# A change to a kernel

A Trainium2 kernel in Tile. Each change is traced through the code before it is run; then its result is given, and at the end why.

## The inputs

From the reference program:

~~~python
D_MODEL = 1024
BATCH = 1
SEQ = 4096
DEPTH = 1
HEAD_DIM = 64
ATTN_WIDTH = D_MODEL // 2
N_ATTN_HEADS = ATTN_WIDTH // HEAD_DIM
SG_WIDTH = D_MODEL // 2
SG_GROUP_DIM = 64
N_SG_GROUPS = SG_WIDTH // SG_GROUP_DIM
SG_CHUNK = 128
MEM_WIDTH = D_MODEL // 2
N_MEM_HEADS = 4
MEM_HEAD_DIM = MEM_WIDTH // N_MEM_HEADS
N_MEM = 256
D_MIX = ATTN_WIDTH + SG_WIDTH + MEM_WIDTH
IN_WIDTHS = (ATTN_WIDTH, ATTN_WIDTH, ATTN_WIDTH, ATTN_WIDTH,
             2 * SG_WIDTH, SG_WIDTH,
             MEM_WIDTH, MEM_WIDTH)
IN_WIDTH = sum(IN_WIDTHS)
DILATED_CONFIGS = ((128, 1), (512, 4), (2048, 16))
BAND_BLOCK = 64
N_REL_BUCKETS = 32
REL_MAX_DISTANCE = 1024
EPS = 1e-6
NEG_BIG = -1e30
kernel_name = "hybrid_dilated_sgu_memory_layer"
_first_inputs = setup_inputs
_narrow_inputs = setup_inputs
~~~

The reference program's inputs, by name, type and shape:

~~~text
x: float32 [1, 4096, 1024]
mem: float32 [1, 256, 1024]
norm_g: float32 [1, 1024]
mem_norm_g: float32 [1, 1024]
w_in: float32 [1, 1024, 4608]
sg_ln_g: float32 [1, 512]
sg_ln_b: float32 [1, 512]
sg_w: float32 [1, 8, 128, 128]
sg_b: float32 [1, 8, 128]
w_mem_kv: float32 [1, 1024, 1024]
w_out: float32 [1, 1536, 1024]
rel_bias: float32 [32, 8]
final_norm_g: float32 [1024]
~~~

## The kernel

This version passes the check below. Parts that the changes do not touch are left out, as marked.

~~~python
import math
from contextlib import ExitStack
import numpy as np
import concourse.bass as bass
import concourse.tile as tile
from concourse import mybir
from concourse.masks import make_identity
F32 = mybir.dt.float32
F32R = mybir.dt.float32r
AF = mybir.ActivationFunctionType
ALU = mybir.AluOpType
AX = mybir.AxisListType
PSUM = bass.MemoryType.PSUM
DRAM = bass.MemoryType.DRAM
S = 4096
D = 1024
KT = 8
P = 128
TT = 512
NT = S // TT
NR = 16
NI = 256
HI = 128
NH = 8
HD = 64
CFG = (1, 4, 16)
EPS = 1e-6
NEG = -1e30
RL = 384
def f(ap):
    return ap.bitcast(F32)
def sig(t, r4):
    return t.rearrange("p (u a b i) -> p a u i b", a=4, b=4, i=4)[:, r4]
def nat(t, r4):
    return t.rearrange("p (u i b a) -> p a u i b", a=4, b=4, i=4)[:, r4]
class Builder:
    def __init__(self, ctx, tc, a):
        self.ctx, self.tc, self.nc, self.a = ctx, tc, tc.nc, a
        nc = self.nc
        self.const = ctx.enter_context(tc.tile_pool(name="const", bufs=1))
        self.dram = ctx.enter_context(tc.tile_pool(name="dram", bufs=1, space=DRAM))
        c = self.const
        self.ident = c.tile([P, P], F32, name="ident")
        make_identity(nc, self.ident)
        self.mhalf = c.tile([P, 8], F32, name="mhalf")
        nc.gpsimd.memset(self.mhalf, -1.0)
        nc.scalar.activation(self.mhalf, self.mhalf, AF.Copy, scale=0.5)
        self.g_in = c.tile([P, KT], F32, name="g_in")
        nc.sync.dma_start(self.g_in, a["norm_gT"])
        self.g_q = c.tile([P, KT], F32, name="g_q")
        nc.vector.tensor_scalar_mul(self.g_q, self.g_in, HD ** -0.5)
        self.g_mem = c.tile([P, KT], F32, name="g_mem")
        nc.sync.dma_start(self.g_mem, a["mem_norm_gT"])
        self.rs_x = c.tile([P, S // P], F32, name="rs_x")
        self.rs_m = c.tile([P, 2], F32, name="rs_m")
        def dt(name, shape):
            t = self.dram.tile(shape, F32, name=name)
            setattr(self, name, t)
        dt("qH", [512, S])
        dt("qL", [512, S])
        dt("kH", [512, S])
        dt("kL", [512, S])
        dt("v1", [S, NH * 2 * HD])
        dt("v4", [S, NH * 2 * HD])
        dt("vF", [S, NH * HD])
        dt("rD", [1, S])
        dt("rM", [1, 256])
        dt("ysg", [S, 512])
        dt("ymT", [512, S])
        dt("GT", [512, S])
        dt("oH", [512, S])
        dt("oL", [512, S])
        dt("lD", [NH, S])
        dt("iD", [NH, S])
        dt("rowD", [3, NH, RL])
        dt("tabD", [NH, P, 3 * 256])
    def after(self, inst, prev):
        if prev is not None:
            self.tc.add_manual_dep(inst.ins, prev.ins.name, mybir.DependencyInfo(mybir.DependencyClass.NoSync, mybir.DependencyReason.DATA),
                                   reason="order")
    def rsqrt(self, out, ss, n, pool):
        nc = self.nc
        w = ss.shape[1]
        t = pool.tile([P, 8], F32, name="rsq_t", tag="rsq_t", bufs=2)
        nc.vector.tensor_scalar(t[:, :w], ss, 1.0 / n, EPS, ALU.mult, ALU.add)
        nc.gpsimd.tensor_tensor(out, t[:, :w], self.mhalf[:, :w], ALU.pow)
    def bias_tables(self, p, pp):
        nc, a = self.nc, self.a
        rb = p.tile([33, NH], F32, name="rb", bufs=1)
        nc.sync.dma_start(rb[:32], a["rel_bias"])
        nc.gpsimd.memset(rb[32:33], NEG)
        for c in range(3):
            oh = p.tile([33, RL], F32, name="oh", bufs=2)
            nc.sync.dma_start(oh, a["onehot"][:, c, :])
            yield
            ps = pp.tile([P, 512], F32, name="btps", tag="misc", bufs=1)
            nc.tensor.matmul(ps[:NH, :RL], rb, oh, start=True, stop=True)
            rows = p.tile([NH, RL], F32, name="rows", bufs=2)
# ... lines 99 to 101 left out
        for i in range(3 * NH + 2):
            yield
            if i < 3 * NH:
                c, h = divmod(i, NH)
                raws[i] = p.tile([P, 256], F32, name="btraw", bufs=3)
                src = self.rowD[c, h]
                nc.sync.dma_start(raws[i], bass.AP(src.tensor, src.offset, [[1, P], [1, 256]]))
            if i >= 2:
                c, h = divmod(i - 2, NH)
                nr = NR // CFG[c]
                tab = p.tile([P, 256], F32, name="bttab", bufs=2)
# ... lines 113 to 123 left out
    def load_w_kt(self, i, src, g, kt):
        nc = self.nc
        pool = self.px if i == 0 else self.pw
        raw = self.px.tile([P, 512], F32, name="raw", tag="raw", bufs=5)
        nc.sync.dma_start(raw, src[kt * P:(kt + 1) * P, :])
        h = pool.tile([P, 512], F32R, name="wh", tag="wh%d" % i, bufs=8)
        lo = pool.tile([P, 512], F32R, name="wl", tag="wl%d" % i, bufs=8)
        nc.scalar.activation(h, raw, AF.Copy, scale=g[:, kt:kt + 1])
        nc.vector.scalar_tensor_tensor(lo, raw, g[:, kt:kt + 1], f(h), ALU.mult, ALU.subtract)
        return h, lo
    def load_w(self, i, src, g):
        hl = [self.load_w_kt(i, src, g, kt) for kt in range(KT)]
        return [x[0] for x in hl], [x[1] for x in hl]
    def w_in(self, c):
        return self.a["w_in"][:, c:c + 512]
    def load_x_kt(self, src, kt, n=TT):
        nc = self.nc
        raw = self.px.tile([P, 512], F32, name="raw", tag="raw", bufs=5)
        nc.sync.dma_start(raw[:, :n], src[kt * P:(kt + 1) * P, :])
        h = self.px.tile([P, TT], F32R, name="xh", tag="xh", bufs=10)
        lo = self.px.tile([P, TT], F32R, name="xl", tag="xl", bufs=10)
        nc.scalar.copy(h[:, :n], raw[:, :n])
        nc.vector.tensor_sub(lo[:, :n], raw[:, :n], f(h[:, :n]))
        return h, lo
    def load_x(self, src, n=TT):
        hl = [self.load_x_kt(src, kt, n) for kt in range(KT)]
        return [x[0] for x in hl], [x[1] for x in hl]
    def mm3(self, out, pairs):
        nc = self.nc
        n = len(pairs)
        for i, ((lh, ll), (rh, rl)) in enumerate(pairs):
            nc.tensor.matmul(out, lh, rh, start=i == 0, stop=False)
            nc.tensor.matmul(out, lh, rl, start=False, stop=False)
            nc.tensor.matmul(out, ll, rh, start=False, stop=i == n - 1)
    def proj_T(self, ps, W, X, cb, n=TT):
        c = slice(cb * P, (cb + 1) * P)
        self.mm3(ps[:, :n], [((W[0][k][:, c], W[1][k][:, c]), (X[0][k][:, :n], X[1][k][:, :n])) for k in range(KT)])
    def proj_N(self, ps, W, X, st):
        c = slice(st * P, (st + 1) * P)
        self.mm3(ps, [((X[0][k][:, c], X[1][k][:, c]), (W[0][k], W[1][k])) for k in range(KT)])
    def split(self, pool, src, shape, tag, bufs, scale=None):
        nc = self.nc
        h = pool.tile(shape, F32R, name=tag + "h", tag=tag + "h", bufs=bufs)
        lo = pool.tile(shape, F32R, name=tag + "l", tag=tag + "l", bufs=bufs)
        nc.scalar.copy(h, src)
        nc.vector.tensor_sub(lo, src, f(h))
        return h, lo
    def proj_T_outer(self, pss, W, X, cbs, mid=None):
        for k in range(KT):
            for ps, cb in zip(pss, cbs):
                c = slice(cb * P, (cb + 1) * P)
                for i, (l, r) in enumerate(((W[0][k][:, c], X[0][k]), (W[0][k][:, c], X[1][k]), (W[1][k][:, c], X[0][k]))):
                    self.nc.tensor.matmul(ps, l, r, start=k == 0 and i == 0, stop=k == KT - 1 and i == 2,
                                          skip_group_check=True)
    def pass_a(self):
        nc, tc, a = self.nc, self.tc, self.a
        with tc.tile_pool(name="pa", bufs=2, reuse_waits="tile") as p, \
                tc.tile_pool(name="ppa", bufs=2, space=PSUM, reuse_waits="tile") as pp:
            def acc():
                return pp.tile([P, 512], F32, name="acc", tag="acc", bufs=7)
            def values(T, X, rs):
                for j in range(4):
                    ps = acc()
                    self.proj_N(ps, self.Wv, X, j)
                    t = p.tile([P, TT], F32, name="t")
                    nc.vector.tensor_scalar_mul(t, ps, rs[:, j:j + 1])
                    vt = p.tile([P, NH, 2, HD], F32R, name="vt")
                    tv = t.rearrange("p (h e) -> p h e", e=HD)
                    nc.scalar.copy(vt[:, :, 0, :], tv)
                    nc.vector.tensor_sub(vt[:, :, 1, :], tv, f(vt[:, :, 0, :]))
                    tok = slice(T * TT + j * P, T * TT + (j + 1) * P)
                    vv = f(vt).rearrange("p h s e -> p (h s e)")
                    nc.sync.dma_start(self.v1[tok, :], vv)
                    for u in range(2):
                        U = 8 * T + 2 * j + u
# ... lines 199 to 201 left out
                        nc.sync.dma_start(bass.AP(self.vF.tensor, self.vF.offset + U * 4 * 512,
                                                  [[NI * 512, 16], [512, 4], [1, 512]]), t[hp])
            def mem_rstd():
                ss = p.tile([P, 4], F32, name="ss")
                for j in range(2):
                    self.sumsq(p, ss, j, a["mem"][j * P:(j + 1) * P, :])
                self.rsqrt(self.rs_m, ss[:, :2], D, p)
            bt = self.bias_tables(p, pp)
            for T in range(NT):
# ... lines 211 to 215 left out
                else:
                    X = self.load_x(xs)
                ss = p.tile([P, 4], F32, name="ss")
# ... lines 219 to 227 left out
                rsb = self.bcast(p, pp.tile([P, 512], F32, name="pr", tag="misc", bufs=1), rs, 4)
# ... lines 229 to 232 left out
                rsn = p.tile([1, TT], F32, name="rsn")
# ... lines 234 to 239 left out
                for W, done, dh, dl in ((Wq, pq, self.qH, self.qL), (Wk, pk, self.kH, self.kL)):
                    for cb in range(4):
# ... lines 242 to 246 left out
                        t = p.tile([P, TT], F32, name="t")
# ... lines 248 to 262 left out
    def sumsq(self, p, ss, j, src):
        xn = p.tile([P, D], F32, name="xn")
        self.nc.sync.dma_start(xn, src)
        self.nc.scalar.activation(xn, xn, AF.Square, accum_out=ss[:, j:j + 1])
    def bcast(self, p, pr, rs, n):
        for j in range(n):
            self.nc.tensor.matmul(pr[:, j * P:(j + 1) * P], rs[:, j:j + 1].broadcast_to([P, P]), self.ident,
                                  start=True, stop=True)
        rsb = p.tile([P, TT], F32, name="rsb", bufs=2)
        self.nc.scalar.copy(rsb[:, :n * P], pr[:, :n * P])
        return rsb
    def pass_b(self):
        nc, tc, a = self.nc, self.tc, self.a
        w_in = a["w_in"]
        with tc.tile_pool(name="pb", bufs=1, reuse_waits="tile") as p, tc.tile_pool(name="ppb", bufs=2, space=PSUM, reuse_waits="tile") as pp:
            rsn = p.tile([P, S // P], F32, name="rsn")
            nc.sync.dma_start(rsn, self.rD.rearrange("a (c p) -> p (a c)", p=P), allow_slow_non_contiguous=True)
            raw = p.tile([P, 8, P], F32, name="sgraw", tag="u")
            nc.sync.dma_start(raw, a["sg_wT"])
            sw = self.split(p, raw, [P, 8, P], "sgw", 1)
            sgb = p.tile([P, 8], F32, name="sgb")
            nc.sync.dma_start(sgb, a["sg_bT"])
            lng = p.tile([P, 512], F32, name="lng")
            nc.sync.dma_start(lng, a["sg_ln_g"].broadcast_to([P, 512]))
            lnb = p.tile([P, 512], F32, name="lnb")
            nc.sync.dma_start(lnb, a["sg_ln_b"].broadcast_to([P, 512]))
            W = {0: self.Wvv}
            for T in range(NT):
                X = self.load_x(a["xT"][:, T * TT:(T + 1) * TT])
                vvh = p.tile([P, 4, 512], F32R, name="vvh")
                vvl = p.tile([P, 4, 512], F32R, name="vvl")
                u = p.tile([P, 4, 512], F32, name="u", tag="u")
                for j in range(4):
                    rs = rsn[:, 4 * T + j:4 * T + j + 1]
                    ps = pp.tile([P, 512], F32, name="acc", tag="acc", bufs=4)
                    self.proj_N(ps, W[0], X, j)
                    t = p.tile([P, 512], F32, name="t", tag="t1", bufs=3)
                    nc.scalar.activation(t, ps, AF.Gelu_apprx_tanh, scale=rs)
                    st = p.tile([P, 6], F32, name="st", bufs=2)
                    nc.vector.bn_stats(st, t)
                    mv = p.tile([P, 2], F32, name="mv", bufs=2)
                    nc.vector.bn_aggr(mv, st)
                    rv = p.tile([P, 1], F32, name="rv", bufs=2)
# ... lines 306 to 315 left out
                for j in range(4):
                    rs = rsn[:, 4 * T + j:4 * T + j + 1]
                    ps = pp.tile([P, 512], F32, name="acc", tag="acc", bufs=4)
                    self.proj_N(ps, W[1], X, j)
                    nc.scalar.activation(u[:, j, :], ps, AF.Gelu_apprx_tanh, scale=rs)
                for j in range(4):
                    rs = rsn[:, 4 * T + j:4 * T + j + 1]
                    ps = pp.tile([P, 512], F32, name="acc", tag="acc", bufs=4)
                    self.proj_N(ps, W[2], X, j)
                    t = p.tile([P, 512], F32, name="t", tag="t1", bufs=3)
                    nc.scalar.activation(t, ps, AF.Silu, scale=rs)
                    nc.vector.tensor_mul(u[:, j, :], u[:, j, :], t)
                for g in range(8):
                    if g % 2 == 0:
                        pm = pp.tile([P, 2, 256], F32, name="pm", bufs=2)
# ... lines 331 to 335 left out
    def pass_c(self, env):
        nc, tc, a = self.nc, self.tc, self.a
        sc = 128 ** -0.5
        with tc.tile_pool(name="pc", bufs=1, reuse_waits="tile") as p, \
                tc.tile_pool(name="ppc", bufs=2, space=PSUM, reuse_waits="tile") as pp:
            kmh = p.tile([P, 4, 256], F32R, name="kmh")
            kml = p.tile([P, 4, 256], F32R, name="kml")
            vmh = p.tile([P, 2, 512], F32R, name="vmh")
            vml = p.tile([P, 2, 512], F32R, name="vml")
            def block(W, X, cb, rsb):
                ps = pp.tile([P, 512], F32, name="acc", tag="acc", bufs=3)
                self.proj_T(ps, W, X, cb)
                t = p.tile([P, TT], F32, name="t", bufs=2)
                nc.vector.tensor_mul(t, ps, rsb)
                return t
            def scores(m, q):
                prs = []
                for s2 in range(2):
                    ps = pp.tile([P, 2, 256], F32, name="s", tag="s", bufs=2)
# ... lines 355 to 357 left out
                    mx = p.tile([P, 2], F32, name="mx", bufs=2)
                    nc.vector.tensor_reduce(mx, ps, AX.X, ALU.max)
                    nc.vector.tensor_scalar_mul(mx, mx, -sc)
                    pr = p.tile([P, 2, 256], F32, name="pr", bufs=3)
                    l = p.tile([P, 2], F32, name="l", bufs=2)
# ... lines 363 to 366 left out
                    for e in range(2):
                        nc.vector.tensor_scalar_mul(pr[:, e, :], pr[:, e, :], l[:, e:e + 1])
                    prs.append(pr)
                return prs
            def transposes(prs):
                pts = []
                for mt in range(2):
                    pt = pp.tile([P, 512], F32, name="pt", tag="pt", bufs=2)
                    for s in range(4):
                        nc.tensor.transpose(pt[:, s * P:(s + 1) * P], prs[s // 2][:, s % 2, mt * P:(mt + 1) * P], self.ident)
                    pts.append(self.split(p, pt, [P, 512], "pt", 2))
                return pts
            def values(m, pts, sil, ts_):
                rows = slice(m * P, (m + 1) * P)
                om = pp.tile([P, 512], F32, name="om", bufs=1)
                self.mm3(om, [((vmh[:, mt, rows], vml[:, mt, rows]), pts[mt]) for mt in range(2)])
                y = p.tile([P, TT], F32, name="y", bufs=2)
                nc.vector.tensor_mul(y, om, sil)
                nc.sync.dma_start(self.ymT[rows, ts_], y)
            def acc(m=0):
                return pp.tile([P, 512], F32, name="acc", tag="acc", bufs=3)
            X = self.load_x(a["memT"], 256)
# ... lines 389 to 398 left out
            W = self.load_w(0, a["w_kv"][:, 512:1024], self.g_mem)
            rsb = self.bcast(p, acc(), rs, 2)
            for m in range(4):
                t = p.tile([P, TT], F32, name="t", bufs=2)
# ... lines 403 to 405 left out
            for j in range(2):
                ps = acc()
                self.proj_N(ps, W, X, j)
                t = p.tile([P, TT], F32, name="t", bufs=2)
# ... lines 410 to 414 left out
            for T in range(NT):
                ts_ = slice(T * TT, (T + 1) * TT)
                X = self.load_x(a["xT"][:, ts_])
                rsb = p.tile([P, TT], F32, name="rsb", bufs=2)
                nc.sync.dma_start(rsb, self.rD[:, ts_].broadcast_to([P, TT]))
                for m in range(4):
# ... lines 421 to 425 left out
                    sil = p.tile([P, TT], F32, name="sil", bufs=3)
# ... lines 427 to 438 left out
    def pass_g(self, env):
        nc, a = self.nc, self.a
        X = self.load_x(a["xT"][:, :TT])
        for T in range(NT):
            ts_ = slice(T * TT, (T + 1) * TT)
            p, hl = None, []
            for m in range(4):
                if p is not env["p"]:
                    p = env["p"]
                    rsb = p.tile([P, TT], F32, name="rsb", bufs=2)
# ... lines 449 to 466 left out
                if T < NT - 1 and m >= 2:
                    for kt in ((0, 1), range(2, KT))[m - 2]:
                        hl.append(self.load_x_kt(a["xT"][:, (T + 1) * TT:(T + 2) * TT], kt))
                t = p.tile([P, TT], F32, name="t", bufs=env["t"])
                nc.vector.tensor_mul(t, ps, rsb)
# ... lines 472 to 474 left out
            X = [x[0] for x in hl], [x[1] for x in hl]
    def attention(self, gates, env, right):
        nc, tc, a = self.nc, self.tc, self.a
        LAG = 5
        units = [(h, half) for h in range(NH) for half in range(2)]
        with tc.tile_pool(name="te", bufs=1, reuse_waits="tile") as te, \
                tc.tile_pool(name="atp", bufs=2, space=PSUM, reuse_waits="tile") as pp, \
                tc.tile_pool(name="atd", bufs=2, space=DRAM) as pd, ExitStack() as late, ExitStack() as mid:
# ... lines 483 to 485 left out
            def groups(half):
                out = []
                for c, d in enumerate(CFG):
                    nr = NR // d
                    w = P // nr
                    for g in range(4):
                        blks = []
                        for jj in range(4):
# ... lines 494 to 497 left out
                            else:
                                cls, J = 4 * g + jj, half
                            nu = 2 * NI // w
                            u0, u1 = max(0, 2 * J - 1), min(nu, 2 * J + 3)
                            r0 = cls if c < 2 else g + 4 * jj
                            blks.append(dict(cls=cls, J=J, u0=u0, u1=u1, o=u0 - (2 * J - 1), n=64 * (u1 - u0),
                                             nA=64 * (2 * J + 1 - u0), nB=64 * (u1 - 2 * J - 1), r0=r0))
                        out.append(dict(c=c, d=d, nr=nr, w=w, g=g, blks=blks, cols=[(4 * g + jj, 16 + 4 * jj + g, 32 + 4 * jj + g)[c] for jj in range(4)]))
                return [out[4 * c + g] for g in range(4) for c in (0, 2, 1)]
            def alloc_unit(u):
                h, half = units[u]
                e = {}
                if half == 0:
                    p = (te, tl)[h % 2]
                    e["k"] = p.tile([P, S], F32R, name="k")
                    e["tab"] = p.tile([P, 3, 256], F32, name="tab")
                else:
                    e["k"], e["tab"] = st[u - 1]["k"], st[u - 1]["tab"]
                p = (te, tl)[u % 2]
                e["qhh"] = p.tile([P, S // 2], F32R, name="qhh")
                e["ql"] = p.tile([P, S // 2], F32R, name="ql")[:HD]
                e["mcol"] = te.tile([P, 48], F32, name="mcol", bufs=2)
# ... lines 520 to 522 left out
            def alloc_out(u):
                e = st[u]
                e["lcol"] = tl.tile([P, 48], F32, name="lcol", bufs=2)
                if u:
                    e["oacc"] = tl.tile([P, S // 2], F32, name="oacc", bufs=2)
                nc.gpsimd.memset(e["oacc"], 0.0)
            def load_unit(u):
                h, half = units[u]
                e = st[u]
                hs = slice(h * HD, (h + 1) * HD)
                qs = slice(half * 2048, (half + 1) * 2048)
                L = [(e["qhh"][:HD], self.qH[hs, qs]), (e["qhh"][HD:], self.qH[hs, qs]), (e["ql"], self.qL[hs, qs])]
                if half == 0:
                    for c in range(2):
                        cs = slice(c * 2048, (c + 1) * 2048)
                        L += [(e["k"][:HD, cs], self.kH[hs, cs]), (e["k"][HD:, cs], self.kL[hs, cs])]
                    L.append((e["tab"], self.tabD[h].rearrange("p (c k) -> p c k", c=3)))
                return [lambda o=o, i=i: nc.sync.dma_start(f(o) if o.dtype == F32R else o, i) for o, i in L]
            def stage1(u, gi, b2):
                e = st[u]
                half = units[u][1]
                G = e["groups"][gi]
                c, d, nr, w = G["c"], G["d"], G["nr"], G["w"]
                if b2 == 0:
                    n_ = max(B["n"] for B in G["blks"])
                    nb = (13 + LAG) // 3
                    e["ring"][gi] = te.tile([P, 4, n_], F32, name="ring", tag="ring%d" % n_, bufs=nb if n_ < 256 else 13 + LAG - nb)
                ring = e["ring"][gi]
                ps = pp.tile([P, 2, 256], F32, name="s", tag="s", bufs=3)
                for b1 in range(2):
                    B = G["blks"][2 * b2 + b1]
# ... lines 554 to 565 left out
                for b1 in range(2):
                    bi = 2 * b2 + b1
                    B = G["blks"][bi]
# ... lines 569 to 577 left out
            def dram4(dr):
                return bass.AP(dr.tensor, dr.offset, [[4, P], [512, 4], [1, 4]])
            def gather(e, col, tag, XQ):
                ps = pp.tile([P, 512], F32, name="x", tag="s" if tag == "m" else "pt", bufs=3)
                nc.tensor.transpose(ps[:16, :P], col[:, 0:16], self.ident)
                p = te if tag == "m" else tl
                rows = p.tile([16, P], F32, name="rows", tag=tag + "rows", bufs=2)
                nc.vector.tensor_copy(rows, ps[:16, :P])
                dr = pd.tile([2, 2048], F32, name=tag + "D", tag=tag + "D")
# ... lines 587 to 589 left out
                t2 = p.tile([P, 2, 16], F32, name="t2", tag=tag + "t2", bufs=2)
                XQ.dma_start(t2, dr.rearrange("c (i r) -> i c r", r=16))
                return t2
            def max_1(u):
                st[u]["t2"] = gather(st[u], st[u]["mcol"], "m", nc.sync)
            def max_2(u):
                e = st[u]
                t = te.tile([P, 16], F32, name="tx", bufs=2)
                self.after(nc.vector.tensor_max(t, e["mcol"][:, 32:48], e["t2"][:, 1, :]), self.last_dve)
                nc.vector.tensor_max(t, t, e["t2"][:, 0, :])
                negm = te.tile([P, 48], F32, name="negm", bufs=2)
                nc.vector.tensor_scalar_mul(negm[:, 32:48], t, -1.0)
                dr = pd.tile([2048], F32, name="nmD")
                XQ = nc.sync
                XQ.dma_start(dr.rearrange("(i r) -> i r", r=16), negm[:, 32:48])
                rows = te.tile([16, P], F32, name="nrows", bufs=2)
# ... lines 606 to 609 left out
            def max_3(u):
                e = st[u]
                ps = pp.tile([P, 512], F32, name="x", tag="s", bufs=3)
                self.after(nc.tensor.transpose(ps[:, :16], e["nrows"], self.ident[:16, :16]), self.last_pe)
                nc.vector.tensor_copy(e["negm"][:, 0:16], ps[:, :16])
            def load_v(u, gi):
                e = st[u]
                h, half = units[u]
                G = e["groups"][gi]
                d, nr, w, blks = G["d"], G["nr"], G["w"], G["blks"]
                if G["c"] < 2:
                    vt = te.tile([P, 5, P], F32R, name="vt", bufs=4)
# ... lines 622 to 624 left out
                    def ld(part, n, U, t, cnt):
                        if d == 4:
                            off = self.v4.offset + (blks[0]["cls"] * 1024 + U * 64) * 1024 + h * P
                            nc.sync.dma_start(f(vt[part:part + n, t:t + cnt, :]),
                                              bass.AP(self.v4.tensor, off, [[1024, n], [P * 1024, cnt], [1, P]]))
                        else:
                            off = self.v1.offset + U * 64 * 1024 + h * P
                            nc.sync.dma_start(f(vt[part:part + n, t:t + cnt, :]),
                                              bass.AP(self.v1.tensor, off, [[1024, n], [P * 1024, cnt], [1, P]]))
                    ld(0, P, U0 + 2 * t0, t0, t1 - t0)
                    if t0 == 1:
                        ld(0, 64, 0, 0, 1)
                    if t1 == 4:
                        ld(64, 64, U0 + 8, 4, 1)
                    e["v", gi] = vt
                else:
                    vz, hz = self.vz[self.nz], self.hz[self.nz]
                    self.nz = (self.nz + 1) % len(self.vz)
                    def src(i, n, j0):
                        return bass.AP(self.vF.tensor, self.vF.offset + ((4 * G["g"] + j0) * NI + i) * 512 + h * HD,
                                       [[512, n], [2 * NI * 512, 2], [1, HD]])
                    nc.sync.dma_start(vz[:, 1 + 2 * (1 - half)::4], src(64, P, 1 - half))
                    for k in range(2):
# ... lines 648 to 652 left out
            def exps(u, gi, b2):
                e = st[u]
                G = e["groups"][gi]
# ... lines 656 to 660 left out
                elif u + gi:
                    e["p", gi] = tm.tile([P, 4, 256], F32, name="p", bufs=3)
# ... lines 663 to 670 left out
            def transposes(u, gi, b2):
                e = st[u]
                half = units[u][1]
                G = e["groups"][gi]
# ... lines 675 to 678 left out
                def part(bi, which):
                    B = blks[bi]
                    if c < 2:
                        return pt_[:, bi, :P] if which == 0 else pt_[:, bi, B["n"] - P:B["n"]]
                    return pt_[:, 192 * bi + 64 * (bi % 2):192 * bi + 64 * (bi % 2) + P]
                if c < 2:
                    if b2 == 0:
                        ph = e.pop("ph", None) or tm.tile([P, 4, 2, P], F32R, name="ph", bufs=2)
                        e["pt", gi] = (ph, tm.tile([P, 4, 2, P], F32R, name="pl", bufs=2))
                    ph, pl = e["pt", gi]
                    pt = pp.tile([P, 4, P], F32, name="pt", bufs=3)
# ... lines 690 to 699 left out
                else:
                    if b2 == 0:
                        pf = tm.tile([P, 4, P], F32, name="pf", bufs=1)
                        pt = pp.tile([P, 4, P], F32, name="pt", bufs=3)
# ... lines 704 to 707 left out
                    else:
                        pq = tm.tile([P, 2, P], F32, name="pq", bufs=1)
                        pt = pp.tile([P, 4, P], F32, name="pt", bufs=3)
# ... lines 711 to 716 left out
            def pv(u, gi):
                e = st[u]
                G = e["groups"][gi]
                c, blks, g = G["c"], G["blks"], G["g"]
                o = pp.tile([P, 512], F32, name="o", bufs=2)
                if c < 2:
                    vt = e.pop(("v", gi))
                    phf, plf = [x.rearrange("p a b q -> p (a b q)") for x in e.pop(("pt", gi))]
                    for t in range(5):
# ... lines 726 to 732 left out
                        for x, src in enumerate((phf, plf)):
                            nc.tensor.matmul(o[:, o0:o1], vt[r0:r1, t, :], src[r0:r1, c0:c1], start=t == 0 and x == 0,
                                             stop=t == 4 and x == 1, skip_group_check=True)
                    dst = e["oacc"][:, 512 * g:512 * (g + 1)] if c == 0 else e["oacc"][:, g::4]
# ... lines 737 to 751 left out
            def finish(u):
                e = st.pop(u)
                h, half = units[u]
                XQ = nc.gpsimd if u < len(units) - 2 else nc.sync
                hs = slice(h * HD, (h + 1) * HD)
                for dst, rows in ((self.oH, slice(0, HD)), (self.oL, slice(HD, P))):
                    XQ.dma_start(dst[hs, half * 2048:(half + 1) * 2048], e["oacc"][rows])
                t2 = gather(e, e["lcol"], "l", XQ)
                t = tl.tile([P, 16], F32, name="tl", bufs=2)
                nc.gpsimd.tensor_add(t, e["lcol"][:, 32:48], t2[:, 1, :])
                nc.gpsimd.tensor_add(t, t, t2[:, 0, :])
                XQ.dma_start(self.lD[h, half * 2048:(half + 1) * 2048].rearrange("(i r) -> i r", r=16), t)
            n1 = 12 * len(units)
            pend = []
            def next_unit(u):
                alloc_unit(u)
                pend.extend(load_unit(u))
            def step1(a1, b2):
                u, gi = divmod(a1, 12)
                if gi == 4 and b2 == 0 and 0 < u < len(units) - 1:
                    next_unit(u + 1)
                if pend:
                    pend.pop(0)()
                stage1(u, gi, b2)
                if gi == 11 and b2 == 1:
                    max_1(u)
            def slot(n, fill):
                if 0 <= n + 3 < n1:
                    load_v(*divmod(n + 3, 12))
                s1 = [(self.a1 + b2 // 2, b2 % 2) for b2 in range(4)]
                if self.a1 < n + 12 + LAG and n not in (1, 4):
                    s1 = s1[:2], s1[2:]
                else:
                    s1 = s1[:1], s1[1:2]
                for b2 in range(2):
                    if 0 <= n < n1:
                        transposes(*divmod(n, 12), b2)
                    m2, m3 = n + LAG - 1, n + 1
                    if b2 == 1 and 12 <= m2 < n1 and m2 % 12 == 0:
                        max_2(m2 // 12)
                    if b2 == 0 and 12 <= m3 < n1 and m3 % 12 == 0:
                        max_3(m3 // 12)
                    for a1, b in s1[b2]:
                        if a1 < n1:
                            step1(a1, b)
                            self.a1 = a1 + b
                    if 0 <= n + 1 < n1:
                        exps(*divmod(n + 1, 12), b2)
                    fill()
                if 0 <= n - 1 < n1:
                    u, gi = divmod(n - 1, 12)
                    pv(u, gi)
                    if gi == 11:
                        finish(u)
            ET = mybir.EngineType
            with tc.manual_schedule(engines={ET.PE, ET.Activation, ET.DVE}):
                with tc.tile_pool(name="pg", bufs=2, reuse_waits="tile") as pg:
                    env["p"], env["t"] = pg, 3
                    env["acc"] = lambda m: pp.tile([P, 512], F32, name="acc", tag="pt", bufs=3) if m < 3 else \
                        pp.tile([P, 512], F32, name="acc", tag="o", bufs=2)
                    done = 0
                    for i, _ in enumerate(gates):
                        if i == 3:
                            alloc_unit(0)
                            pend.extend(load_unit(0))
                        if 3 <= i < 8 and pend:
                            pend.pop(0)()
                            if pend:
                                pend.pop(0)()
                        while done < 24 and done < (i - 8) * 2:
                            step1(*divmod(done, 2))
                            done += 1
                        if i == 22:
                            max_2(0)
                        if i == 25:
                            max_3(0)
                        if i == 26:
                            right.close()
                            tl = late.enter_context(tc.tile_pool(name="tl", bufs=1, side="right", reuse_waits="tile"))
                            st[0]["oacc"] = tl.tile([P, S // 2], F32, name="oacc", bufs=2)
                            next_unit(1)
                            while pend:
                                pend.pop(0)()
                            load_v(0, 0)
            with tc.manual_schedule(engines={ET.PE, ET.Activation, ET.DVE}):
                self.a1 = 12
                tm = mid.enter_context(tc.tile_pool(name="tm", bufs=1, side="right", reuse_waits="tile"))
                self.nz = 0
                st[0]["ph"] = tm.tile([P, 4, 2, P], F32R, name="ph", bufs=2)
                st[0]["p", 0] = tm.tile([P, 4, 256], F32, name="p", bufs=3)
                self.vz = [tm.tile([P, 9, HD], F32, name="vz%d" % i) for i in range(2)]
                self.hz = [tm.tile([P, 2, P], F32, name="hz%d" % i) for i in range(2)]
                for t in self.vz + self.hz:
                    nc.gpsimd.memset(t, 0.0)
                load_v(0, 1)
                out = Output(self, te, tl, pp, late, mid)
                for n in range(-1, n1 + 2):
                    slot(n, out.fill)
                    out.beside(n - n1)
                out.run(a["out"])
LOAD_W = [-29, -28, -27, -26, -23, -22, -21, -20, -17, -16, -13, -12, -10, -9, -7, -6, -5, -4, -3, -1]
SPLIT_W = [-27, -26, -25, -24, -21, -20, -16, -14, -13, -11, -10, -8, -7, -5, -4, -2, -1, 0, 1]
class Output:
    def __init__(self, b, te, tl, pp, late, mid):
        self.b, self.nc, self.a = b, b.nc, b.a
        self.te, self.tl, self.pp, self.late, self.mid = te, tl, pp, late, mid
        self.W = [([None] * 12, [None] * 12) for _ in range(2)]
        self.filler = iter(())
        self.Y = [[None] * 2 for _ in range(3)]
    def weights(self, i):
        kt, cg = self.todo[i]
        raw = self.raw[i % 4]
        self.b.after(self.nc.sync.dma_start(raw, self.a["w_out"][kt * P:(kt + 1) * P, cg * 512:(cg + 1) * 512]), self.b.last_dve)
    def split_w(self, i, fast=False):
        nc = self.nc
        kt, cg = self.todo[i]
        h, lo = self.W[cg][0][kt], self.W[cg][1][kt] = next(self.place)
        raw = self.raw[i % 4]
        if fast:
            nc.scalar.copy(h, raw)
            nc.vector.tensor_sub(lo, raw, f(h))
        else:
            nc.gpsimd.tensor_copy(h, raw)
            nc.gpsimd.tensor_sub(lo, raw, f(h))
    def places(self):
        te = self.te
        def several(tag, n):
            t = te.tile([P, 2 * n, 512], F32R, name="w" + tag, tag=tag)
            for i in range(n):
                yield t[:, 2 * i], t[:, 2 * i + 1]
        yield from several("k", 4)
        yield from several("ql", 2)
        for _ in range(12):
            t = te.tile([P, 2, 512], F32R, name="wring", tag="ring256", bufs=12)
            yield t[:, 0], t[:, 1]
        for _ in range(3):
            yield [te.tile([P, 512], F32R, name="wr", tag="ring192", bufs=6) for _ in range(2)]
        yield [te.tile([P, 512], F32R, name="wv", tag="vt", bufs=4) for _ in range(2)]
        for i in range(2):
            t = self.p.tile([P, 2, 512], F32R, name="wp%d" % i)
            yield t[:, 0], t[:, 1]
    def beside(self, n):
        te, tl = self.te, self.tl
        if n < -29:
            return
        if n == -29:
            self.place = self.places()
            raw = te.tile([P, 4, 512], F32, name="raw", tag="qhh")
            self.raw = [raw[:, i] for i in range(4)]
            self.todo = [(kt, cg) for rg in (1, 2, 0) for cg in range(2) for kt in range(4 * rg, 4 * rg + 4)]
        if n in LOAD_W:
            self.weights(LOAD_W.index(n))
        if n in SPLIT_W:
            self.split_w(SPLIT_W.index(n))
        if n == -16:
            k = tl.tile([P, 2, 4, 512], F32R, name="sg", tag="k")
            self.sg = [k[:, i] for i in range(2)]
            self.mm = [tl.tile([P, 4, 512], F32R, name="mm" + t, tag=t) for t in ("qhh", "ql")]
            self.sgn = [p.tile([P, 512], F32, name="sgn", tag="tab") for p in (te, tl)]
            self.load_sg(0)
            ym = f(self.sg[1]).rearrange("p (i a) b -> p i (a b)", i=4)
            self.ym = [ym[:, i].rearrange("p (b t) -> p b t", t=NI) for i in range(2)]
            self.load_mm(0)
        if n == -14:
            self.prep_sg(0)
            self.load_sg(1)
            self.accs = [self.pp.tile([P, 512], F32, name="acc", tag="s", bufs=3) for _ in range(3)]
            self.filler = self.partial()
        if n == -12:
            self.prep_mm(0)
        if n == -10:
            self.load_l(0)
        if n == -7:
            self.inv_l(0)
        if n == -8:
            self.aa = [tl.tile([P, 4, 512], F32R, name="aa", tag="oacc", bufs=2)]
        if n == -6:
            self.att = []
            for i, t in enumerate((self.mm[1], self.sg[1])):
                t = f(t).rearrange("p j (b t) -> p j b t", t=NI)
                self.att.append([t[:, j] for j in range(4)])
                self.load_att(0, self.att[i], slice(2 * i, 2 * i + 2))
        if n == -4:
            sc = [te.tile([P, 2, NI], F32, name="sc", tag="ring192", bufs=6) for _ in range(2)]
            self.prep = [self.prep_att(0, self.att[i], slice(2 * i, 2 * i + 2), sc, self.nc.vector) for i in range(2)]
        for i in range(2):
            if n in (i - 4, i - 3):
                next(self.prep[i], None)
    def partial(self):
        for rg in (1, 2):
            for i in (0, 2, 1):
                yield from self.mms(self.accs[i], 0, i // 2, i % 2, (rg,))
    def fill(self):
        for _ in range(2):
            m = next(self.filler, None)
            if m:
                m()
    def inv_l(self, half):
        self.nc.vector.reciprocal(self.lt, self.lt)
        self.nc.sync.dma_start(self.half_l(self.b.iD, half), self.lt)
    def load_l(self, half):
        self.lt = self.tl.tile([P, P], F32, name="lt", bufs=1)
        self.nc.sync.dma_start(self.lt, self.half_l(self.b.lD, half))
    def half_l(self, t, half):
        return t.rearrange("h (a t) -> h a t", t=P)[:, 16 * half:16 * half + 16, :]
    def load_sg(self, r):
        ysr = self.b.ysg.rearrange("(r i) d -> r i d", r=NR)
        for hf in range(2):
            self.nc.sync.dma_start(self.sgn[hf], ysr[r, hf * P:(hf + 1) * P, :])
    def prep_sg(self, r):
        nc = self.nc
        t = self.sg[r % 2].rearrange("p (s a) (b t) -> p s (a b) t", s=2, t=NI)
        for c2 in range(2):
            ps = self.pp.tile([P, 2, NI], F32, name="tp", tag="pt", bufs=3)
            for c1 in range(2):
                for hf in range(2):
                    cb = 2 * c2 + c1
                    nc.tensor.transpose(ps[:, c1, hf * P:(hf + 1) * P], self.sgn[hf][:, cb * P:(cb + 1) * P], self.b.ident)
            h, lo = t[:, 0, 2 * c2:2 * c2 + 2], t[:, 1, 2 * c2:2 * c2 + 2]
            nc.scalar.copy(h, ps)
            nc.vector.tensor_sub(lo, ps, f(h))
        self.Y[1][r % 2] = t[:, 0], t[:, 1]
    def load_mm(self, r):
        for i in range(2):
            self.nc.sync.dma_start(self.ym[i], self.cols(self.b.ymT, r)[:, 2 * i:2 * i + 2])
    def cols(self, t, r):
        return t[:, r * NI:(r + 1) * NI].rearrange("(b p) t -> p b t", p=P)
    def prep_mm(self, r):
        t = self.mm[r % 2].rearrange("p (s a) (b t) -> p s (a b) t", s=2, t=NI)
        for i in range(2):
            h, lo = t[:, 0, 2 * i:2 * i + 2], t[:, 1, 2 * i:2 * i + 2]
            self.nc.scalar.copy(h, self.ym[i])
            self.nc.vector.tensor_sub(lo, self.ym[i], f(h))
        self.Y[2][r % 2] = t[:, 0], t[:, 1]
    def load_att(self, r, at, bs=slice(0, 4)):
        nc, b = self.nc, self.b
        oh, ol, gt, lv = at
        n = bs.stop - bs.start
        for e in range(2):
            src = bass.AP(b.iD.tensor, b.iD.offset + (2 * bs.start + e) * S + r * NI, [[0, HD], [2 * S, n], [1, NI]])
            nc.sync.dma_start(lv[e * HD:(e + 1) * HD], src)
        for t, src in ((gt, b.GT), (oh, b.oH), (ol, b.oL)):
            nc.sync.dma_start(t, self.cols(src, r)[:, bs])
    def prep_att(self, r, at, bs=slice(0, 4), sc=None, nc_mul=None):
        nc = self.nc
        oh, ol, gt, lv = at
        g, o = sc or (gt, oh)
        (nc_mul or nc.gpsimd).tensor_mul(g, gt, lv)
        nc.vector.tensor_add(o, oh, ol)
        nc.vector.tensor_mul(o, o, g)
        yield
        t = self.aa[r % 2].rearrange("p (s a) (b t) -> p s (a b) t", s=2, t=NI)
        nc.scalar.copy(t[:, 0, bs], o)
        nc.vector.tensor_sub(t[:, 1, bs], o, f(t[:, 0, bs]))
        self.Y[0][r % 2] = t[:, 0], t[:, 1]
    def mms(self, ps, r, hf, cg, rgs):
        nc = self.nc
        ts_ = slice(hf * P, (hf + 1) * P)
        wh, wl = self.W[cg]
        for rg in rgs:
            yh, yl = self.Y[rg][r % 2]
            for k in range(4):
                kt = 4 * rg + k
                for i, (l, w) in enumerate(((yh, wh), (yh, wl), (yl, wh))):
                    yield lambda l=l[:, k, ts_], w=w[kt], a=rg == 1 and k + i == 0, o=rg == 0 and k == 3 and i == 2: \
                        nc.tensor.matmul(ps, l, w, start=a, stop=o, skip_group_check=True)
    def load_xt(self, r, hf):
        self.xt[hf] = self.p.tile([P, D], F32, name="xt", bufs=2)
        self.nc.sync.dma_start(self.xt[hf], self.a["x"].rearrange("(r i) d -> r i d", r=NR)[r, hf * P:(hf + 1) * P, :])
    def resid(self, ps, hf, cg):
        x = self.xt[hf][:, cg * 512:(cg + 1) * 512]
        self.nc.vector.tensor_add(x, ps, x)
        if cg == 0:
            self.ss[hf] = self.p.tile([P, 2], F32, name="ss", bufs=2)
        junk = self.pp.tile([P, 512], F32, name="junk", tag="o", bufs=2)
        self.nc.scalar.activation(junk, x, AF.Square, accum_out=self.ss[hf][:, cg:cg + 1])
    def norm(self, out, r, hf):
        nc, p, xt = self.nc, self.p, self.xt[hf]
        ss = p.tile([P, 1], F32, name="st", bufs=2)
        nc.vector.tensor_add(ss, self.ss[hf][:, 0:1], self.ss[hf][:, 1:2])
        rs = p.tile([P, 1], F32, name="rs", bufs=2)
        self.b.rsqrt(rs, ss, D, p)
        nc.vector.scalar_tensor_tensor(xt, xt, rs, self.fg, ALU.mult, ALU.mult)
        nc.sync.dma_start(out.rearrange("(r i) d -> r i d", r=NR)[r, hf * P:(hf + 1) * P, :], xt)
        if r < NR - 1:
            self.load_xt(r + 1, hf)
    def run(self, out):
        nc, te, tl = self.nc, self.te, self.tl
        self.mid.close()
        self.p = self.late.enter_context(self.b.tc.tile_pool(name="p3", bufs=1, side="right", reuse_waits="tile"))
        for i in range(20, 23):
            self.weights(i)
        self.split_w(19, True)
        self.weights(23)
        self.aa.append(tl.tile([P, 4, 512], F32R, name="aa", tag="oacc", bufs=2))
        self.ym = [te.tile([P, 2, NI], F32, name="ym", tag="vt", bufs=4) for _ in range(2)]
        self.fg = self.p.tile([P, D], F32, name="fg")
        nc.sync.dma_start(self.fg, self.a["final_g"].broadcast_to([P, D]))
        self.xt, self.ss = [None, None], [None, None]
        for hf in range(2):
            self.load_xt(0, hf)
        for m in self.filler:
            m()
        self.load_mm(1)
        for i in range(20, 24):
            self.split_w(i, True)
        def att():
            return [self.p.tile([P, 4, NI], F32, name=n) for n in ("oh", "ol", "gt", "lv")]
        at = att()
        self.load_att(1, at)
        for r in range(NR):
            for i in range(4):
                hf, cg = divmod(i, 2)
                if r == 0 and i < 3:
                    ps, rgs = self.accs[i], (0,)
                else:
                    ps, rgs = self.pp.tile([P, 512], F32, name="acc", tag="s", bufs=3), (1, 2, 0)
                for m in self.mms(ps, r, hf, cg, rgs):
                    m()
                self.resid(ps, hf, cg)
                if i == 0 and r < NR - 1:
                    self.prep_sg(r + 1)
                    self.prep_mm(r + 1)
                    if r < NR - 2:
                        self.load_sg(r + 2)
                        self.load_mm(r + 2)
                    if r == 2:
                        self.load_l(1)
                        self.inv_l(1)
                if i == 1:
                    self.norm(out, r, 0)
                    if r < NR - 1:
                        for _ in self.prep_att(r + 1, at):
                            pass
                        if r < NR - 2:
                            at = att()
                            self.load_att(r + 2, at)
            self.norm(out, r, 1)
def build(tc, a, phases="ABCT3", dump=None):
    with ExitStack() as ctx:
        b = Builder(ctx, tc, a)
        with ExitStack() as right:
            b.px = right.enter_context(tc.tile_pool(name="px", bufs=2, side="right", reuse_waits="tile"))
            env = {}
            with tc.tile_pool(name="pw", bufs=2, reuse_waits="tile") as b.pw:
                b.pass_a()
                b.pass_b()
                gates = b.pass_g(env)
                for _ in b.pass_c(env):
                    next(gates)
            b.attention(gates, env, right)
        if dump:
            for k, v in dump.items():
                tc.nc.sync.dma_start(v, getattr(b, k))
def t5_bucket(rel):
    half = 16
    max_exact = half // 2
    ret = (rel > 0).astype(np.int32) * half
    n = np.abs(rel)
    large = max_exact + (np.log(np.maximum(n, 1).astype(np.float32) / max_exact)
                         / math.log(1024 / max_exact) * (half - max_exact)).astype(np.int32)
    large = np.minimum(large, half - 1)
    return (ret + np.where(n < max_exact, n, large)).astype(np.int32)
def onehot():
    o = np.zeros((33, 3, RL), np.float32)
    for c, d in enumerate(CFG):
        rel = 191 - np.arange(RL)
        ok = np.abs(rel) <= 64
        bk = np.where(ok, t5_bucket(rel * d), 32)
        o[bk, c, np.arange(RL)] = 1.0
    return o
def arrange(inputs):
    i = {k: np.asarray(v) for k, v in inputs.items()}
    x = np.ascontiguousarray(i["x"][0])
    xT = np.ascontiguousarray(x.T)
    return {
        "x": x,
        "xT": xT,
        "x_s": np.ascontiguousarray(x.reshape(64, 4, 4, 4, D).transpose(0, 3, 2, 1, 4).reshape(S, D)),
        "xT_s": np.ascontiguousarray(xT.reshape(D, 64, 4, 4, 4).transpose(0, 1, 4, 3, 2).reshape(D, S)),
        "mem": np.ascontiguousarray(i["mem"][0]),
        "memT": np.ascontiguousarray(i["mem"][0].T),
        "norm_gT": np.ascontiguousarray(i["norm_g"][0].reshape(KT, P).T),
        "mem_norm_gT": np.ascontiguousarray(i["mem_norm_g"][0].reshape(KT, P).T),
        "w_in": np.ascontiguousarray(i["w_in"][0]),
        "sg_ln_g": np.ascontiguousarray(i["sg_ln_g"]),
# ... lines 1138 to 1146 left out
_OUT_SHAPE = (S, D)
def kernel(**inputs):
# ... lines 1149 to 1153 left out
    for name, arr in arrs.items():
        arrays[f"in_{name}"] = arr
        a[name] = nc.dram_tensor(f"in_{name}", arr.shape, mybir.dt.from_np(arr.dtype), kind="ExternalInput").ap()
    a["out"] = nc.dram_tensor("out_y", _OUT_SHAPE, F32, kind="ExternalOutput").ap()
# ... lines 1158 to 1162 left out
~~~

## The check

Each version is built for the chip and then run in the instruction-level simulator with its race detector on. The run must end, and the outputs must be finite and agree with the reference within bounds. A version can fail by a data race, a semaphore race, a deadlock, NaN or inf, wrong values, a read of memory that it has not written, or a refusal by the build. The simulator fills memory that was never written with NaN and refuses most reads of bytes that still belong to an earlier tile. Tile gives a tile its slot at its first write; tiles of one tag take their slots in the order in which the code first writes them, while other ready work may be reordered; a deadlock over slots is found when the kernel is built.

## Change 1, to the kernel above

~~~diff
--- before.py
+++ after.py
@@ -849,7 +849,7 @@
                     slot(n, out.fill)
                     out.beside(n - n1)
                 out.run(a["out"])
-LOAD_W = [-29, -28, -27, -26, -23, -22, -21, -20, -17, -16, -13, -12, -10, -9, -7, -6, -5, -4, -3, -1]
+LOAD_W = [-29, -28, -27, -26, -23, -22, -21, -20, -17, -16, -13, -12, -10, -9, -7, -6, -5, -4, -3, -1, 0, 1, -1, 0]
 SPLIT_W = [-27, -26, -25, -24, -21, -20, -16, -14, -13, -11, -10, -8, -7, -5, -4, -2, -1, 0, 1]
 class Output:
     def __init__(self, b, te, tl, pp, late, mid):
@@ -860,13 +860,15 @@
         self.Y = [[None] * 2 for _ in range(3)]
     def weights(self, i):
         kt, cg = self.todo[i]
-        raw = self.raw[i % 4]
+        if i >= 22:
+            self.raw.append(self.te.tile([P, 512], F32, name="raw", tag="vt", bufs=4))
+        raw = self.raw[i]
         self.b.after(self.nc.sync.dma_start(raw, self.a["w_out"][kt * P:(kt + 1) * P, cg * 512:(cg + 1) * 512]), self.b.last_dve)
     def split_w(self, i, fast=False):
         nc = self.nc
         kt, cg = self.todo[i]
         h, lo = self.W[cg][0][kt], self.W[cg][1][kt] = next(self.place)
-        raw = self.raw[i % 4]
+        raw = self.raw[i]
         if fast:
             nc.scalar.copy(h, raw)
             nc.vector.tensor_sub(lo, raw, f(h))
@@ -897,10 +899,11 @@
         if n == -29:
             self.place = self.places()
             raw = te.tile([P, 4, 512], F32, name="raw", tag="qhh")
-            self.raw = [raw[:, i] for i in range(4)]
+            self.raw = [raw[:, i % 4] for i in range(22)]
             self.todo = [(kt, cg) for rg in (1, 2, 0) for cg in range(2) for kt in range(4 * rg, 4 * rg + 4)]
-        if n in LOAD_W:
-            self.weights(LOAD_W.index(n))
+        for i in range(24):
+            if LOAD_W[i] == n:
+                self.weights(i)
         if n in SPLIT_W:
             self.split_w(SPLIT_W.index(n))
         if n == -16:
@@ -1039,10 +1042,7 @@
         nc, te, tl = self.nc, self.te, self.tl
         self.mid.close()
         self.p = self.late.enter_context(self.b.tc.tile_pool(name="p3", bufs=1, side="right", reuse_waits="tile"))
-        for i in range(20, 23):
-            self.weights(i)
         self.split_w(19, True)
-        self.weights(23)
         self.aa.append(tl.tile([P, 4, 512], F32R, name="aa", tag="oacc", bufs=2))
         self.ym = [te.tile([P, 2, NI], F32, name="ym", tag="vt", bufs=4) for _ in range(2)]
         self.fg = self.p.tile([P, D], F32, name="fg")
~~~

### Trace

1. The diff, hunk by hunk.
 - `LOAD_W`: four entries are appended, so weight pieces 20, 21, 22, 23 load at n = 0, 1, -1, 0.
 - `weights`: for i >= 22 a new te tile `[P, 512]` F32, tag `vt`, bufs=4, is appended to `self.raw`; the index becomes `self.raw[i]` instead of `i % 4`.
 - `split_w`: the same index change.
 - `beside`, n == -29: `self.raw` becomes 22 views of the four quarters of the `qhh` tile.
 - `beside`, load test: `LOAD_W.index(n)` becomes a loop over 24 indices.
 - `run`: the loads of 20 to 23 are removed.

2. Reach of the new entries. `n1 = 12 * len(units)` = 12*16 = 192. The loop `for n in range(-1, n1 + 2)` calls `out.beside(n - n1)`, whose last arguments are -1, 0, 1. All four loads are issued before `out.run`. The list has 24 entries, so `LOAD_W[i]` stays in range.

3. Does `self.raw[i]` name the right tile? At n=-1 the loop meets i=19 (raw view 3), then i=22, which appends and becomes index 22. At n=0 it meets i=20 (view 0), then i=23, which appends index 23. At n=1 it meets i=21 (view 1). Indices 22 and 23 match their appended tiles. `LOAD_W` now repeats -1 and 0, but the loop replaced `index`, so no entry is skipped.

4. Is a `qhh` quarter overwritten before its split? SPLIT_W positions: 15 at -2, 16 at -1, 17 at 0, 18 at 1; piece 19 is split in `run`. Load 20 goes to view 0 at n=0; the previous holder, piece 16, is split at n=-1. Load 21 goes to view 1 at n=1; piece 17 is split at n=0. Load 19 goes to view 3 at n=-1; piece 15 is split at n=-2. In the middle, load 8 (n=-17) follows split 4 (n=-21). Each read is traced before the overwriting DMA, so Tile adds the WAR wait. Views 2 and 3 keep pieces 18 and 19 until their splits. This closes.

5. Who holds tag `vt` when raw 22 arrives? `load_v` makes a `vt` tile for c < 2 only. The group order is `for c in (0, 2, 1)`, so the last unit has its last four c<2 tiles at gi 6, 8, 9, 11. `load_v(n + 3)` writes gi 11 at relative n=-4. `pv(n - 1)` reads gi 6 at slot -5, gi 8 at -3, gi 9 at -2, gi 11 at 0. With four slots the last four holders are those four. Raw 22 (n=-1) takes gi 6's slot and raw 23 (n=0) takes gi 8's slot, both already read in program order. A slot holds at least 5*128*4 = 2560 bytes, and a raw tile needs 2048. No growth and no misfit.

6. Who comes next on tag `vt`? In `run`: `self.ym = [te.tile([P, 2, NI], F32, name="ym", tag="vt", bufs=4) for _ in range(2)]`, first written by `self.load_mm(1)`. These take the slots of gi 9 and gi 11. The four slots now hold raw 22, raw 23, ym0, ym1.

7. Does anything else claim `vt` after that? `places()` yields, in order: 4 from `k` (0 to 3), 2 from `ql` (4, 5), 12 from `ring256` (6 to 17), 3 from `ring192` (18 to 20), then `yield [te.tile([P, 512], F32R, name="wv", tag="vt", bufs=4) for _ in range(2)]` (21), then two from `self.p` (22, 23). Places are consumed in split order, so piece 21 receives the two `wv` tiles. These are the fifth and sixth `vt` tiles of this stretch. Previously the tail was ym0, ym1, wv0, wv1, exactly four; now it is six.

8. Can wv0 obtain a slot? Its first write is `nc.scalar.copy(h, raw)` in `split_w(21, True)`. A release must come from one of the four holders.
 - raw 22: its readers are the `nc.scalar.copy` and `nc.vector.tensor_sub` of `split_w(22, True)`, which follow in `for i in range(20, 24)`.
 - raw 23: its readers are in `split_w(23, True)`, later still.
 - ym0, ym1: first read by `self.prep_mm(r + 1)` inside the r loop, after all the splits, and rewritten by `self.load_mm(r + 2)` up to r=13, so they are released much later.
 No holder is released by work ahead of split 21.

9. Could the splits be reordered so that 22 runs first? The code stands under `with tc.manual_schedule(engines={ET.PE, ET.Activation, ET.DVE})`, and `out.run(a["out"])` is inside that block. With `fast=True`, both operations of each split are on Activation and DVE, whose order is therefore the written one. Activation must issue piece 21's copy before piece 22's copy. Piece 21's copy waits for a `vt` slot that only piece 22's copy and subtract, or piece 23's, or the later `prep_mm` calls, can free. That is a cycle: the wait is on the same engine's own later instruction. The Trainium skill's architecture overview says each engine has its own instruction stream, so no other stream can issue the missing copy.

10. Does moving the DMAs help? Raw 22 and raw 23 load early, but loading frees nothing; release depends on the readers. Delaying the first write of ym does not help either, since one tag is first written in code order and `load_mm(1)` precedes the split loop.

11. Remaining places. The removed `run` loads have no waits of their own in the printed lines; Tile derives them. `self.split_w(19, True)` reads view 3 and writes a `ring192` place, untouched by the new tiles. Pieces 22 and 23 write `self.p` tiles made after `self.p` is entered in `run`. Operands remain F32 SBUF tiles on ACT and DVE, so no legality question arises. The left-out lines of `load_v` do not alter the tag, which is printed with its allocation.

12. Weighing. Indices and `qhh` reuse are sound. The tag `vt` holds four slots against six tiles: raw 22 and raw 23 are live until splits 22 and 23, while split 21, ordered earlier on Activation, needs two of those slots and ym keeps the others. This holds on every schedule that keeps Activation in order. The forecast is a deadlock over slots, found when the kernel is built.

Verdict before the run: it deadlocks (chance of passing: 4 in 100).

### Result

The version deadlocked.

~~~text
DeadlockException: Deadlock detected!
Tile wv_24815 (needed by I-24817, InstTensorCopy from kernel.py::873) is waiting for a slot of tag 'vt' of pool 'te' (bufs=4); all of that tag's slots are held by raw_24729, raw_24766, ym_24789, ym_24790.
Tile xt_24895 (needed by I-24896, InstDMACopy from kernel.py::1023) is waiting for a slot of tag 'xt' (without tag= or offset=, a tile's tag is its name) of pool 'p3' (bufs=2); all of that tag's slots are held by xt_24793, xt_24795.
Tile gt_24904 (needed by I-24908, InstDMACopy from kernel.py::997) is waiting for a slot of tag 'gt' (without tag= or offset=, a tile's tag is its name) of pool 'p3' (bufs=1); all of that tag's slots are held by gt_24827.
Tile oh_24902 (needed by I-24909, InstDMACopy from kernel.py::997) is waiting for a slot of tag 'oh' (without tag= or offset=, a tile's tag is its name) of pool 'p3' (bufs=1); all of that tag's slots are held by oh_24825.
Tile ol_24903 (needed by I-24910, InstDMACopy from kernel.py::997) is waiting for a slot of tag 'ol' (without tag= or offset=, a tile's tag is its name) of pool 'p3' (bufs=1); all of that tag's slots are held by ol_24826.
Tile lv_25098 (needed by I-25099, InstDMACopy from kernel.py::995) is waiting for a slot of tag 'lv' (without tag= or offset=, a tile's tag is its name) of pool 'p3' (bufs=1); all of that tag's slots are held by lv_24905.
If the tiles on a line above must be live at the same time, raise bufs= for their tag or give some of them another tag.
  line 1158, in kernel: with tile.TileContext(nc) as tc:
~~~

## Trying a fix

Steps 6 to 9 found it: wv_24815, piece 21's place, waits at line 873 while raw_24729, raw_24766, ym_24789 and ym_24790 hold all four `vt` slots. Pieces 22 and 23 must be split first, into `self.p` places, so that piece 21 inherits both raw slots.

~~~diff
--- before.py
+++ after.py
@@ -889,8 +889,8 @@
         for _ in range(3):
             yield [te.tile([P, 512], F32R, name="wr", tag="ring192", bufs=6) for _ in range(2)]
-        yield [te.tile([P, 512], F32R, name="wv", tag="vt", bufs=4) for _ in range(2)]
         for i in range(2):
             t = self.p.tile([P, 2, 512], F32R, name="wp%d" % i)
             yield t[:, 0], t[:, 1]
+        yield [te.tile([P, 512], F32R, name="wv", tag="vt", bufs=4) for _ in range(2)]
     def beside(self, n):
         te, tl = self.te, self.tl
@@ -1054,5 +1054,5 @@
             m()
         self.load_mm(1)
-        for i in range(20, 24):
+        for i in (20, 22, 23, 21):
             self.split_w(i, True)
         def att():
~~~

Splits 22 and 23 now write `wp0` and `wp1` and release both raw tiles before split 21 writes the two `wv` tiles. Four `vt` slots then suffice, beside the two live `ym` tiles, and no tile is added or enlarged. All weights are ready before the row loop. The `xt`, `gt`, `oh`, `ol` and `lv` waits look like consequences of the stalled engines. The remaining risk is a second fault around the early loads of pieces 20 and 21. Chance of passing: 88 in 100.

The patched version passed the check.

The pass confirms that splits 22 and 23, with places in `self.p`, free two `vt` slots for the `wv` pair; the patched version was not run on a chip. It cures the fault and keeps every early load; piece 21 is merely split last. The two hunks were tested together only. "Pieces 22 and 23 must be split first" is too strong: another tag for the raw tiles, given space, would also break the cycle.

## Why change 1 failed

The deciding rule comes from the check: Tile gives a tile its slot at its first write, and tiles of one tag are first written in code order. The next tile of a full tag therefore needs a holder whose last use does not itself wait for that write, through a dependency or through an engine order that is kept.

Before the change, pieces 20 to 23 were loaded into quarters of the `qhh` tile. The last four `vt` tiles were then the two `ym` and the two `wv`, exactly as many as the tag has slots.

On a chip. The build stops while the instructions are being ordered, so no program exists and nothing reaches a chip.

The trace in hindsight. The forecast of a deadlock was right. Steps 7 to 9 decided it, and they hold: 4 + 2 + 12 + 3 = 21 places come before the `wv` pair, so piece 21 receives it.

Step 9 takes it that `tc.manual_schedule` keeps Activation in written order. That is read from its name and the printed engine set; both runs fit it. Step 10 holds only while `self.load_mm(1)` stands before the split loop: by the same rule, with that call moved behind the loop, the `wv` pair would claim the slots of gi 9 and gi 11 and `ym` those of the raw tiles. Step 11 calls the operands F32, but the places are F32R, as they were before the change; the verdict does not rest on it. The patched version passes with the early loads in place, so the fault lay in the order in which `vt` slots were freed and claimed, not in the time of the loads.

To carry over. When a change puts more or longer-lived tiles into an existing tag, list every later tile of that tag in first-write order and check that each one's slot is released by work that does not have to wait for its first write.
